# A change to a kernel

A Trainium2 kernel in Tile. Each change is traced through the code before it is run; then its result is given, and at the end why.

## The inputs

From the reference program:

~~~python
D_MODEL = 1024
BATCH = 1
SEQ = 512
DEPTH = 2
HEAD_DIM = 64
A_Q_HEADS = 8
A_KV_HEADS = 2
A_GROUP = A_Q_HEADS // A_KV_HEADS
WINDOW = 128
BLOCK = 128
B_HEADS = 8
A_WIDTH = A_Q_HEADS * HEAD_DIM
A_KV_WIDTH = A_KV_HEADS * HEAD_DIM
B_WIDTH = B_HEADS * HEAD_DIM
ATTN_WIDTH = A_WIDTH + B_WIDTH
ATTN_SPLITS = (A_WIDTH, A_KV_WIDTH, A_KV_WIDTH, B_WIDTH, B_WIDTH, B_WIDTH, B_HEADS, ATTN_WIDTH)
ATTN_IN = sum(ATTN_SPLITS)
REL_BUCKETS = 32
REL_MAX_EXACT = 16
REL_MAX_DIST = 128
LRU_WIDTH = D_MODEL
LRU_BLOCKS = 8
LRU_BLOCK_W = LRU_WIDTH // LRU_BLOCKS
CONV_WIDTH = 4
LRU_C = 8.0
N_ATTN_LAYERS = (DEPTH + 1) // 2
N_LRU_LAYERS = DEPTH // 2
EPS = 1e-6
NSA_HEADS = 8
NSA_GROUPS = 2
NSA_HPG = NSA_HEADS // NSA_GROUPS
CMP_LEN = 32
CMP_STRIDE = 16
CMP_HIDDEN = 256
SEL_BLK = 64
N_SEL = 16
WINDOW_2 = 512
DSA_HEADS = 8
DSA_KV_RANK = 128
IDX_HEADS = 8
IDX_DIM = 64
DSA_TOPK = 256
DIFF_HEADS = 8
DIFF_DIM = 64
D_FF = 4 * D_MODEL
NUM_BUCKETS = 32
MAX_DISTANCE = 128
def setup_inputs(seed=0):
    out = dict(first_inputs(seed))
    for name, value in second_inputs(seed + 1).items():
        if name != "x":
            out[name + "_2"] = value
    return out
def setup_inputs(seed=0):
    import zlib
    import numpy as np
    out = dict(_drawn_inputs(seed))
    spreads = {}
    factors = {'rel_bias': 8.0,
     'norm_g': 6.516,
     'ada_b': 2.855,
     'attn_sinks': 8.0,
     'attn_b_f': 3.394,
     'lru_conv_b': 4.838,
     'lru_b_a': 8.0,
     'lru_b_x': 8.0,
     'ada_b_2': 3.618,
     'nsa_pe_k_2': 8.0,
     'nsa_w1_k_2': 3.467,
     'nsa_w2_k_2': 3.543,
     'dsa_kv_norm_2': 8.0,
     'diff_subln_2': 8.0}
    for name, (base, spread) in spreads.items():
        noise = np.random.default_rng([zlib.crc32(name.encode()), seed]).standard_normal(out[name].shape)
        drawn = base * np.exp(spread * noise) if base else spread * noise
        out[name] = __import__('jax').numpy.asarray(drawn.astype(out[name].dtype))
    for name, factor in factors.items():
        out[name] = (out[name] * factor).astype(out[name].dtype)
    return out
~~~

## The kernel

This version passes the check below. Parts that the changes do not touch are left out, as marked.

~~~python
import math
from contextlib import ExitStack
import numpy as np
import concourse.bass as bass
import concourse.tile as tile
from concourse import mybir
from concourse._compat import with_exitstack
F32 = mybir.dt.float32
F32R = mybir.dt.float32r
AF = mybir.ActivationFunctionType
OP = mybir.AluOpType
AX = mybir.AxisListType
PSUM = bass.MemoryType.PSUM
DRAM = bass.MemoryType.DRAM
D = 1024
S = 512
KC = D // 128
NB = S // 128
# ... lines 19 to 28 left out
    return ((a, a + n),)
def _pair(base, j):
    return _t(base + j * 64, 64) + _t(base + (j + 4) * 64, 64)
def _weave(w, a):
    out, used = [], 0
    for i, x in enumerate(w):
        out.append(x)
        want = -(-(i + 1) * len(a) // len(w))
# ... lines 37 to 42 stand in the diff
    src, b = _ada_src(s)
    return [("c", src, _t(b + j * 128) + _t(b + D + j * 128), (s, j, k)) for j in range(KC) for k in range(2)]
def _ada_row(s):
    src, b = _ada_src(s)
    return [("r", src, _t(b + 2 * D + q * 256, 256), (s, q, k)) for q in range(4) for k in range(2)]
def _w(src, *tiles):
    return [("w", src, t, None) for t in tiles]
def _cols(src, start, n):
    return _w(src, *[_t(start + 128 * i) for i in range(n)])
def _tm(src, *groups):
    return [("t", src, g, k) for g in groups for k in range(2)]
def _out(src, k0, c, scale=None):
    return [("o", src, (k0 + g, half), scale) for half in range(2) for g in range(0, c, 2)]
def _mlp(l, s):
    items, k = [], 0
    for n, c in enumerate(MLP_CHUNKS):
        last = n == len(MLP_CHUNKS) - 1
        items += _cols(f"mlp_w1_2/{l}", 128 * k, c) + _out(f"mlp_w2_2/{l}", k, c, s if last else None)
        k += c
    return items
def _items():
    w = "attn_w_in/0"
    first = sum((_pair(0, j) for j in range(4)), ()) + _t(512, 256)
    c = _ada_cols(0)
    it = []
    for j in range(KC):
        it += c[2 * j:2 * j + 2] + [("k", w, first, j)]
    w0 = _tm(w, _t(2304, 8) + _t(1792, 252), _t(2044, 260)) + _cols(w, 1280, 4) + _cols(w, 768, 4)
# ... lines 71 to 77 stand in the diff
    w2 += _cols(w, 512, 2) + _cols(w, 768, 1) + _cols(w, 1024, 1)
    w2 += [("n", f"nsa_w1_{n}_2/0", (k, 4), 256) for n in "kv" for k in range(0, 16, 4)]
# ... lines 80 to 96 stand in the diff
    if kind == "o":
        return 2 * 512
    if kind == "n":
        return p[1] * extra
    return {"w": KC, "k": 1}.get(kind, KC // 2) * sum(b - a for a, b in p)
ITEMS = _items()
VECS = [("c", 8), ("c2", 8), ("ng", 16), ("adab", 6 * 16), ("cw", 32), ("cb", 8), ("ba", 8), ("bx", 8), ("lam", 8),
        ("fg", 8), ("lng", 32), ("lnb", 32), ("sub", 1), ("pek", 16), ("pev", 16), ("w2k", 128), ("w2v", 128)]
ROWS = [("fg", 1024), ("lng", 4096), ("lnb", 4096), ("gate", 6144), ("sink", 8), ("bf", 8), ("kvn", 128), ("lam", 256)]
# ... lines 106 to 112 left out
VOFF, NV = _offsets(VECS)
# ... lines 114 to 139 left out
def _arrays(i):
    def mat(src):
        name, l = src.split("/")
# ... lines 143 to 145 left out
    for kind, src, p, extra in ITEMS:
        if src == "uk_uv":
            a = np.concatenate([i["dsa_w_uk_2"][0].reshape(128, 512), i["dsa_w_uv_2"][0].reshape(128, 512)], axis=1)
        elif kind == "o":
            m = mat(src)
            if src.startswith(("attn", "ev")):
                m = m[swap]
            k, half = p
            a = m[k * 128:k * 128 + 256, half * 512:half * 512 + 512].reshape(2, 128, 512).transpose(1, 0, 2)
        elif kind == "n":
            a = mat(src)[p[0] * 128:(p[0] + p[1]) * 128].reshape(p[1], 128, extra).transpose(1, 0, 2)
        else:
            m = np.concatenate([mat(src)[:, a:b] for a, b in p], axis=1)
            a = m.reshape(KC, 128, m.shape[1]).transpose(1, 0, 2)
# ... lines 160 to 196 left out
def tile_two_blocks(ctx: ExitStack, tc: tile.TileContext, A: dict, out: bass.AP, dbg=None):
    nc = tc.nc
    V, ACT, G, PE = nc.vector, nc.scalar, nc.gpsimd, nc.tensor
    ctx.enter_context(tc.manual_schedule())
    sb = ctx.enter_context(tc.tile_pool(name="sb", bufs=1))
    pp = ctx.enter_context(tc.tile_pool(name="pp", bufs=1, space=PSUM))
    dr = ctx.enter_context(tc.tile_pool(name="dr", bufs=1, space=DRAM))
    count = [0]
    def tl(shape, tag, bufs=1, dt=F32):
        count[0] += 1
        return sb.tile(shape, dt, tag=tag, bufs=bufs, name=f"{tag}_{count[0]}")
    NPS = {"A": 4, "B": 2, "C": 2}
    def pt_(tag):
        count[0] += 1
        return pp.tile([128, 512], F32, tag=tag, bufs=NPS[tag], name=f"ps{tag}_{count[0]}")
    def buf(k, dt=F32):
        return tl([128, KC, S], f"P{k}", 1, dt)
    def new_h(k):
        return buf(k, F32R), buf(k + 1, F32R)
    def show(name, ap):
        if dbg is not None and name in dbg:
# ... lines 218 to 226 left out
    def vc(name, a=0, n=None):
        o, w = VOFF[name]
        return vec[:, o + a:o + (w if n is None else a + n)]
# ... lines 230 to 243 left out
    def small(n, tag="sm", bufs=8):
        return tl([128, n], f"{tag}{n}", bufs)
    def rsqrt(o, v):
        n = v.shape[-1]
        G.tensor_tensor(o, v, half_neg.to_broadcast([128, n]) if n > 1 else half_neg, OP.pow)
# ... lines 249 to 255 left out
    for it in ITEMS:
# ... lines 257 to 262 left out
    st = {"loaded": 0, "proc": 0, "acc": None, "go": False}
    raw, hl = {}, {}
    ready, released, done = [], set(), [False] * len(ITEMS)
# ... lines 266 to 280 left out
    def split(i):
        w = _width(ITEMS[i])
        kind, src, p, s = ITEMS[i]
# ... lines 284 to 292 left out
    def flush():
        while pend:
            pend.pop(0)()
    def ada(i):
        kind, src, p, (s, j, kh) = ITEMS[i]
# ... lines 298 to 314 left out
        if kind == "c":
            if j == 0:
                ada_col[s] = tl([128, 2, 8], "adac", 4)
            def fin():
                ps = pt_("C")
                for q in range(2):
                    PE.matmul(ps[:, q:q + 1], acc[:, q * 128:q * 128 + 128], ones[:, 0:1], start=True, stop=True)
                V.tensor_copy(ada_col[s][:, :, j], ps[:, 0:2])
        else:
# ... lines 324 to 326 left out
            def fin():
                ps = pt_("C")
                PE.matmul(ps[:, :256], ones, acc, start=True, stop=True)
                g = grow[s][:, j * 256:j * 256 + 256]
                V.scalar_tensor_tensor(g, ps[:, :256], 0.0 if s < 2 else 1.0, g, OP.add, OP.add)
# ... lines 332 to 346 left out
    class Weight:
        def __init__(self, i):
            self.i = i
            w = _width(ITEMS[i])
            if is_w[i]:
                k = {"w": KC, "t": 4, "o": 2, "k": 6}[ITEMS[i][0]]
# ... lines 353 to 357 left out
    def process():
        i = st["proc"]
        load()
        assert st["loaded"] > i and can(i), (i, ITEMS[i])
        if ITEMS[i][0] in "cr":
            ada(i)
            done[i] = True
        else:
            if is_w[i]:
                split(i)
                done[i] = True
            ready.append(i)
        st["proc"] = i + 1
        load()
    def ahead():
        while st["go"] and st["proc"] < len(ITEMS) and len(ready) < LOOK and st["loaded"] > st["proc"] and can(st["proc"]):
            process()
    def get():
        while not ready:
            process()
        w = Weight(ready.pop(0))
        ahead()
        return w
    def rel(w):
        if is_w[w.i]:
            released.add(word[w.i])
        else:
            done[w.i] = True
            load()
        ahead()
    def mm3(ps, lh, ll, rh, rl, start, stop):
        PE.matmul(ps, lh, rh, start=start, stop=False)
        PE.matmul(ps, lh, rl, start=False, stop=False)
        PE.matmul(ps, ll, rh, start=False, stop=stop)
    def fm_k(ps, w, h, k, t0=0, n=S):
        mm3(ps[:, t0:t0 + n], w.h[:, k, :], w.l[:, k, :], h[0][:, k, t0:t0 + n], h[1][:, k, t0:t0 + n], k == 0, k == KC - 1)
    def tm_half(ps, w, n, h, tb, kh):
        t = slice(tb * 128, tb * 128 + 128)
        for k in range(4):
            mm3(ps[:, :n], h[0][:, 4 * kh + k, t], h[1][:, 4 * kh + k, t], w.h[:, k, :n], w.l[:, k, :n],
                k + kh == 0, k + kh == 4)
    late, defer = [], []
    def run_late():
        while late:
            late.pop(0)()
    def run_deferred(n=None):
        for _ in range(len(defer) if n is None else n):
            defer.pop(0)()
    def fm_steps(h, ev):
        box = {}
        def a():
            n = len(defer)
# ... lines 410 to 416 stand in the diff
            rel(box["w"])
            late.append(lambda: ev(box["ps"]))
        return [a, b]
    def tm_steps(h, n, ev):
        box = {}
        def step(tb):
            def f():
                nd = len(defer)
                if tb == 0:
                    box["w"] = [get(), get()]
                ps = pt_("A")
                for kh in range(2):
                    tm_half(ps, box["w"][kh], n, h, tb, kh)
                    if tb == NB - 1:
                        rel(box["w"][kh])
                run_deferred(nd)
                late.append(lambda: ev(tb, ps))
# ... lines 434 to 442 left out
    def copy_to(dst, scale=None):
        def ev(ps):
            if scale is None:
                ACT.copy(dst, ps)
            else:
                ACT.mul(dst, ps, scale)
        return ev
    def rms(src, dst, eps):
        ss, v, rs = small(1), small(1), small(1)
        ACT.activation(dst, src, AF.Square, accum_out=ss)
# ... lines 453 to 468 stand in the diff
                    PE.transpose(ps[:, q * 256 + t * 128:q * 256 + t * 128 + 128],
                                 n[:, 2 * half + t, (2 * b + q) * 128:(2 * b + q) * 128 + 128], ident)
            for q in range(2):
                c = 2 * b + q
                f = tl([128, 512], "h32", 3)
                t = slice(half * 256, half * 256 + 256)
                ACT.activation(f[:, :256], ps[:, q * 256:q * 256 + 256], AF.Identity, bias=bc[:, c:c + 1], scale=sc[:, c:c + 1])
                if q == 0:
                    V.tensor_copy(h[0][:, c, t], f[:, :256])
                else:
                    ACT.copy(h[0][:, c, t], f[:, :256])
                V.tensor_tensor(h[1][:, c, t], f[:, :256], h[0].bitcast(F32)[:, c, t], OP.subtract)
# ... lines 481 to 483 left out
    def mod_cols(s, g, b=None):
        o, _ = VOFF["adab"]
        ab = vec[:, o + 16 * s:o + 16 * s + 16].rearrange("p (a b) -> p a b", a=2)
        t = tl([128, 2, 8], "adat", 2)
        V.tensor_tensor(t, ada_col[s], ab, OP.add)
        sc = tl([128, 2, 8], "modc", 2)
        V.tensor_scalar(sc[:, 1, :], t[:, 1, :], 1.0, None, OP.add)
        if b is None:
            V.tensor_copy(sc[:, 0, :], t[:, 0, :])
        else:
            u = small(8)
            V.tensor_tensor(u, sc[:, 1, :], b, OP.mult)
# ... lines 496 to 540 stand in the diff
        V.tensor_tensor(t, ps, grow[s][:, f], OP.mult)
        if alpha is None:
            V.tensor_tensor(x[:, tb, f], x[:, tb, f], t, OP.add)
        else:
            V.scalar_tensor_tensor(x[:, tb, f], x[:, tb, f], alpha, t, OP.mult, OP.add)
    def out_steps(s, y, k0, alpha):
        box = {}
        def step(half, tb):
            f, t = slice(half * 512, half * 512 + 512), slice(tb * 128, tb * 128 + 128)
            def go():
                if tb == 0:
                    box[half] = [get(), get()]
                ps = pt_("A")
                for k in range(4):
                    w = box[half][k // 2]
                    mm3(ps, y[0][:, k0 + k, t], y[1][:, k0 + k, t], w.h[:, k % 2, :], w.l[:, k % 2, :], k == 0, k == 3)
                    if tb == NB - 1 and k % 2:
                        rel(w)
                late.append(lambda: accumulate(s, tb, f, ps, alpha))
            return go
        return [step(half, tb) for half in range(2) for tb in range(NB)]
    def out_chunk(s, y, c, alpha):
        for half in range(2):
            pss = [pt_("A") for _ in range(NB)]
            for g in range(0, c, 2):
                w = get()
                for tb in range(NB):
                    t = slice(tb * 128, tb * 128 + 128)
                    for k in range(2):
                        mm3(pss[tb], y[0][:, g + k, t], y[1][:, g + k, t], w.h[:, k, :], w.l[:, k, :], g + k == 0, g + k == c - 1)
# ... lines 571 to 593 stand in the diff
        G.dma_start(t, row_ap(name, k * D, D))
        return t
    def affine(g, b):
        for tb in range(NB):
            G.tensor_tensor(x[:, tb, :], x[:, tb, :], g, OP.mult)
            if b is not None:
                G.tensor_tensor(x[:, tb, :], x[:, tb, :], b, OP.add)
    brow = [dr.tile([8, BAND], F32, name="brow0"), dr.tile([16, BL], F32, name="brow1")]
    brep = [dr.tile([8, 128, BAND], F32, name="brep0"), dr.tile([16, 128, BL], F32, name="brep1")]
    def bias_rows():
        oh, bsb = erow[0:33, 0:BAND + BL], erow[0:16, BAND + BL:2 * (BAND + BL)]
        parts = []
        for c0, n, o, w in ((0, 8, 0, BAND), (8, 16, BAND, 512), (8, 16, BAND + 512, BL - 512)):
            ps = pt_("A")
            PE.matmul(ps[:n, :w], tab[:, c0:c0 + n], oh[:, o:o + w], start=True, stop=True)
            parts.append((bsb[:n, o:o + w], ps[:n, :w]))
        def rest():
            for d, ps in parts:
                ACT.copy(d, ps)
            G.dma_start(brow[0], bsb[:8, :BAND])
            G.dma_start(brow[1], bsb[:16, BAND:])
        return rest
    def replicate(k):
        r0, w = brow[k][0:1, :], (BAND, BL)[k]
        G.dma_start(brep[k], bass.AP(tensor=r0.tensor, offset=r0.offset, ap=[[w, 8 + 8 * k], [0, 128], [1, w]]))
    def bias_pair(ha, hb, n=512):
        t = tl([128, 2, 512], "bias", 2)
        for k, h in enumerate((ha, hb)):
            b, w = (brep[0][h], BAND) if h < 8 else (brep[1][h - 8], BL)
            G.dma_start(t[:, k, :n], bass.AP(tensor=b.tensor, offset=b.offset + 127, ap=[[w - 1, 128], [1, n]]))
        return t
    def pipeline(units, fill=(), need=None):
        fill, n = list(fill), len(units)
        total, taken = len(fill), 0
        def pop(upto):
            nonlocal taken
            while taken < min(upto, total):
# ... lines 631 to 651 left out
        while taken < total:
# ... lines 653 to 655 left out
        PE.matmul(ps, q, k, start=True, stop=True)
# ... lines 657 to 665 left out
        ps = pt_("B")
# ... lines 667 to 669 left out
    def unit(segs, pv_blocks, coef=None, before=None, sums=None, finish=None):
# ... lines 671 to 684 left out
        def n_():
# ... lines 686 to 707 left out
    def dense_unit(qbs, q, k, v, before, pvo, coef=None, first=True, last=True, finish=None):
# ... lines 709 to 741 left out
        ps = pt_("B")
# ... lines 743 to 745 left out
        V.scalar_tensor_tensor(col0[:, 1, j:j + 1], ps[:, 1:2], one_b[:, j:j + 1], vc("ng", j, 1), OP.add, OP.mult)
# ... lines 747 to 754 left out
    held = []
# ... lines 756 to 796 left out
        ps = pt_("B")
        for tb in range(NB):
# ... lines 799 to 802 left out
    def ev_f(tb, ps):
        V.tensor_tensor(ftok[:, tb, :], ps[:, 0:8], bfrow, OP.add)
        ACT.copy(bv[:, tb, 0:252], ps[:, 8:260])
# ... lines 806 to 823 left out
    def forget_sums():
        softplus_neg(nlogf.rearrange("p a b -> p (a b)"), ftok.rearrange("p a b -> p (a b)"), 32)
        def sums():
# ... lines 827 to 846 left out
    def stage(j):
        def fin():
            ACT.copy(fa[:, j, :], pvs[j])
        return fin
    units = []
    for j in range(4):
        bt = {}
        def before(z, segs, j=j, bt=bt):
# ... lines 855 to 859 left out
        def sums(segs, m, l, j=j):
# ... lines 861 to 882 left out
    fill.append(forget_sums)
# ... lines 884 to 890 left out
    for j in range(4):
        fbt = {}
        def before(z, segs, j=j, fbt=fbt):
            if not fbt:
                t = tl([128, 2, 512], "bias", 2)
                G.dma_start(t, bass.AP(tensor=frow[0:1, :].tensor, offset=frow[0:1, :].offset + 2 * j * S,
                                       ap=[[0, 128], [S, 2], [1, S]]))
                fbt[0] = t
            for g in segs:
                b, o, n, qb = g["b"], g["o"], g["n"], g["qb"]
                G.tensor_scalar(z[:, b, o:o + n], fbt[0][:, b, :n], 1.0, nftot[:, qb, 2 * j + b:2 * j + b + 1], OP.mult, OP.add)
                G.tensor_tensor(z[:, b, o + n - 128:o + n], z[:, b, o + n - 128:o + n], cm, OP.add)
                g["bias"] = z[:, b, o:o + n]
        for qbs in QGROUPS:
            units.append(dense_unit(qbs, bq[:, j, :], bk[:, j, :], lambda b, kb, j=j: bv[:, kb, 128 * j + 64 * b:128 * j + 64 * b + 64],
# ... lines 906 to 908 left out
    def gated(c):
        def f():
            if not y:
                y.extend(new_h(0))
            t = tl([128, 512], "h32", 3)
# ... lines 914 to 917 left out
    for c in range(KC):
# ... lines 919 to 926 left out
    n1 = tl([128, NB, D], "acc")
    h = new_h(2)
    wax = [tl([128, 8, 128], "pt", 2) for _ in range(2)]
    for k in range(2):
        G.dma_start(wax[k].rearrange("p a b -> p (a b)"), A["lruw"][:, k * 1024:k * 1024 + 1024])
    sp4 = tl([128, 8], "sp4")
    softplus_neg(sp4, vc("lam"), 8)
    V.tensor_scalar(sp4, sp4, -4.0, None, OP.mult)
    hb = tl([128, 16], "hb")
    V.tensor_scalar(hb, vc("ba", 0, 16), 0.5, None, OP.mult)
    L = {}
    def lru_front(c):
        def ev(ps):
            if not L:
                L["hs"], t = buf(0), buf(1)
                L["a"], L["w"] = t[:, 0:4, :], t[:, 4:8, :]
                a = tl([128, NB, D], "acc")
                L["gx"] = a[:, 0:2, :].rearrange("p a b -> p (a b)").rearrange("p (t c) -> p t c", t=4)
            xp = tl([128, D], "z", 4)
            V.memset(xp[:, 0:3], 0.0)
            ACT.copy(xp[:, 3:515], ps)
            xc = tl([128, 512], "h32", 3)
            V.tensor_scalar(xc, xp[:, 3:515], vc("cw", 24 + c, 1), vc("cb", c, 1), OP.mult, OP.add)
            for j in range(3):
                V.scalar_tensor_tensor(xc, xp[:, j:j + 512], vc("cw", 8 * j + c, 1), xc, OP.mult, OP.add)
            def rest():
                pr, pi = pt_("B"), pt_("B")
                PE.matmul(pr, wax[0][:, c, :], xc, start=True, stop=True)
                PE.matmul(pi, wax[1][:, c, :], xc, start=True, stop=True)
                rt, t = xp[:, 512:1024], xp[:, 0:512]
                a, w, gx = (L[n][:, c % 4, :] for n in ("a", "w", "gx"))
                ACT.activation(rt, pr, AF.Tanh, bias=hb[:, c:c + 1], scale=0.5)
                it = tl([128, 512], "h32", 3)
                ACT.activation(it, pi, AF.Tanh, bias=hb[:, 8 + c:9 + c], scale=0.5)
                ACT.activation(t, rt, AF.Tanh, bias=sp4[:, c:c + 1], scale=sp4[:, c:c + 1])
                ACT.activation(a, rt, AF.Exp, bias=sp4[:, c:c + 1], scale=sp4[:, c:c + 1])
                V.scalar_tensor_tensor(gx, it, 1.0, xc, OP.add, OP.mult)
                ACT.activation(it, a, AF.Square)
                V.scalar_tensor_tensor(w, it, 1.0, t, OP.add, OP.mult)
            defer.append(rest)
        return ev
    def lru_scan(c4):
        def f():
            for c in range(c4, c4 + 4):
                ACT.activation(L["w"][:, c % 4, :], L["w"][:, c % 4, :], AF.Sqrt, scale=-0.25)
            for c in range(c4, c4 + 4):
# ... lines 973 to 985 stand in the diff
            lru_scan(0)()
        b()
        run_late()
    def lru_gate(c):
        def ev(ps):
            th = tl([128, 512], "h32", 3)
            ACT.activation(th, ps, AF.Tanh, scale=0.5)
            V.scalar_tensor_tensor(th, th, 1.0, ps, OP.add, OP.mult)
            V.scalar_tensor_tensor(L["hs"][:, c, :], L["hs"][:, c, :], 0.5, th, OP.mult, OP.mult)
        return ev
    for c in range(KC):
        a, b = fm_steps(h, lru_gate(c))
        a()
        if c == 0:
            lru_scan(4)()
        b()
        if c == KC - 1:
            y = new_h(2)
            for k in range(KC - 1):
                split_to(y, k, L["hs"][:, k, :])
        run_late()
    split_to(y, KC - 1, L["hs"][:, KC - 1, :])
    run(out_steps(1, y, 0, None))
    h = new_h(0)
# ... lines 1010 to 1015 left out
    def ev_first(tb, ps):
# ... lines 1017 to 1022 left out
        ACT.activation(gt[:, tb, :], ps[:, 200:224], AF.Tanh, scale=0.5)
        b6, mv, v = small(6), small(2), small(1)
# ... lines 1025 to 1028 left out
        rs = small(1)
        rsqrt(rs, v)
        V.scalar_tensor_tensor(ik2[:, 1, :], ps[:, 72:200], rs, kvn, OP.mult, OP.mult)
        def tr():
            pb = pt_("B")
            for q in range(2):
                PE.transpose(pb[:, q * 128:q * 128 + 128], ik2[:, q, :], ident)
            ACT.copy(ikT[:, tb * 128:tb * 128 + 128], pb[:, 0:128])
            ACT.copy(ckT[:, tb * 128:tb * 128 + 128], pb[:, 128:256])
        defer.append(tr)
    def iq_to(j):
        def ev(ps):
            if not B2:
# ... lines 1042 to 1059 stand in the diff
    nq, dq = fa[:, 0:4, :], fa[:, 4:8, :]
    iq, kh_ = fb[:, 0:4, :], fb[:, 4:8, :]
    V.tensor_scalar(gt, gt, 0.5, 0.5, OP.mult, OP.add)
    fm_group(h, [iq_to(2), iq_to(3)])
    ac = tl([128, NB, D], "acc")
    vh = ac[:, 0:2, :].rearrange("p a b -> p (a b)").rearrange("p (t c) -> p t c", t=NB)
    iscr = ac[:, 2:4, :].rearrange("p a b -> p (a b)")
    isc = {1: iscr[:, 0:256], 2: iscr[:, 256:640], 3: iscr[:, 640:1152]}
    rounds = []
    def top_round(qb, last):
        def f():
            m8 = small(8)
# ... lines 1072 to 1076 left out
    def index_steps():
        def step(qb, jp):
            n = 128 * qb + 128
            def f():
                pss = [pt_("A"), pt_("A")]
                for b in range(2):
                    qk(pss[b][:, :n], iq[halves(b), jp, qb * 128:qb * 128 + 128], ikT[halves(b), 0:n])
                def after():
                    for b in range(2):
                        t = tl([128, 512], "h32", 3)
                        ACT.activation(t[:, :n], pss[b][:, :n], AF.Relu)
# ... lines 1088 to 1092 left out
                    if jp == 3:
                        V.tensor_tensor(isc[qb][:, n - 128:n], isc[qb][:, n - 128:n], cm, OP.subtract)
                        for r in range(TOPK // 8):
                            rounds.append(top_round(qb, r == TOPK // 8 - 1))
                late.append(after)
            return f
        return [step(qb, jp) for qb in (3, 2, 1) for jp in range(4)]
    def top(n):
        for _ in range(min(n, len(rounds))):
            rounds.pop(0)()
    xw = {}
    def ev_window(name):
        def ev(ps):
# ... lines 1106 to 1110 left out
            for g in range(2):
                for a in range(2):
                    src = z[:, g, 16 * a:16 * a + 496].rearrange("p (n r t) -> p r n t", r=8, t=2)[:, :, :, 0]
                    G.tensor_tensor(xw[name][:, 8 * a:8 * a + 8, g, :], src,
                                    vc("pe" + name, 8 * a, 8)[:, :, None].to_broadcast([128, 8, NCMP]), OP.add)
        return ev
    idx = index_steps()
    for k, ev in enumerate((ev_window("k"), ev_window("v"), copy_to(ksT), copy_to(kwT))):
# ... lines 1119 to 1129 left out
    def compress(name):
        pss = [pt_("A"), pt_("A")]
# ... lines 1132 to 1148 left out
        ACT.activation(t, t, AF.Tanh, scale=math.sqrt(2.0 / math.pi))
        if name == "k":
            V.scalar_tensor_tensor(u, t, 1.0, u, OP.add, OP.mult)
            def fin():
                ps = pt_("C")
                for g in range(2):
                    for mt in range(2):
                        PE.matmul(ps[halves(g), 0:NCMP], vc("w2k", 64 * mt, 64), u[:, mt, g * NCMP:g * NCMP + NCMP],
                                  start=mt == 0, stop=mt == 1)
                V.tensor_scalar(kcT[:, 0:NCMP], ps[:, 0:NCMP], 0.5, None, OP.mult)
        else:
# ... lines 1160 to 1165 left out
            def fin():
                ps = pt_("C")
                for g in range(2):
                    for mt in range(2):
                        PE.matmul(ps[:, 64 * g:64 * g + 64], hv[:, mt, g].rearrange("p a b -> p (a b)"), vc("w2v", 64 * mt, 64),
                                  start=mt == 0, stop=mt == 1)
                V.tensor_scalar(vcr.rearrange("p a b -> p (a b)"), ps[:, 0:128], 0.5, None, OP.mult)
# ... lines 1173 to 1191 left out
        ps = pt_("A")
        PE.matmul(ps, ukv[:, jp * 128:jp * 128 + 128], ckT, start=True, stop=True)
        ACT.copy(kh_[:, jp, :], ps)
    for tb in range(NB):
        ps = pt_("A")
# ... lines 1197 to 1203 left out
    def compressed(qb):
        def f():
            t = slice(qb * 128, qb * 128 + 128)
            pss = [pt_("A"), pt_("A")]
# ... lines 1208 to 1210 left out
            def after():
# ... lines 1212 to 1227 left out
                def fin():
                    pb = pt_("B")
                    for b in range(2):
                        PE.transpose(pb[:, b * 128:b * 128 + 128], zt[:, 0, b * 128:b * 128 + 128], ident)
                    ACT.copy(pct[:, :, t], pb[:, 0:256].rearrange("p (a b) -> p a b", a=2))
                defer.append(fin)
            late.append(after)
# ... lines 1235 to 1239 left out
    run_deferred()
    y = []
    def finish_plain(c):
        def fin():
            if not y:
                y.extend(new_h(0))
            ACT.copy(y[0][:, c, :], pvs[c])
            V.tensor_tensor(y[1][:, c, :], pvs[c], y[0].bitcast(F32)[:, c, :], OP.subtract)
        return fin
    pvs.clear()
    units = []
    for hp in range(4):
        before = causal_bias(8 + hp, 12 + hp)
# ... lines 1253 to 1269 left out
        for qbs in QGROUPS:
            units.append(dense_unit(qbs, nq[:, hp, :], ksT, lambda b, kb: vs[:, kb, 64 * b:64 * b + 64], before, pvo, coef(1), qbs == QGROUPS[0], False))
            units.append(dense_unit(qbs, nq[:, hp, :], kwT, lambda b, kb: vw[:, kb, 64 * b:64 * b + 64], before, pvo, coef(2), False, False,
                                    tail(qbs)))
    tops = []
    while rounds:
        tops.append(rounds.pop(0))
    pipeline(units, tops)
    units = []
    for j in range(4):
        bt = {}
        def before(z, segs, j=j, bt=bt):
            if not bt:
                bt[0] = bias_pair(16 + 2 * j, 17 + 2 * j)
            for g in segs:
                b, o, n, qb = g["b"], g["o"], g["n"], g["qb"]
                g["bias"] = bt[0][:, b, 512 - n:512]
                if qb:
                    G.tensor_tensor(z[:, b, o:o + n], g["bias"], isc[qb], OP.add)
                    g["bias"] = z[:, b, o:o + n]
        for qbs in QGROUPS:
            units.append(dense_unit(qbs, dq[:, j, :], kh_[:, j, :], lambda b, kb, j=j: vh[:, kb, 128 * j + 64 * b:128 * j + 64 * b + 64],
                                    before, lambda b, qb, j=j: pv_out(4 + j, b, qb),
                                    finish=finish_plain(4 + j) if qbs == QGROUPS[-1] else None))
# ... lines 1294 to 1303 stand in the diff
                if not F:
                    F.extend(new_h(kf))
                t = tl([128, 512], "h32", 3)
                ACT.activation(t, ps, AF.Relu)
# ... lines 1308 to 1322 stand in the diff
            if not D4:
# ... lines 1324 to 1338 stand in the diff
    ac = tl([128, NB, D], "acc")
    for j in range(4):
        run(tm_steps(h, 256, lambda tb, ps, j=j: (ACT.copy if tb % 2 else V.tensor_copy)(ac[:, tb, 256 * j:256 * j + 256], ps[:, :256])))
    lbuf = tl([128, 512], "h32", 3)
    lrow = lbuf[:, 0:256].rearrange("p (a b) -> p a b", a=4)
    G.dma_start(lrow.rearrange("p a b -> p (a b)"), row_ap("lam", 0, 256))
    lsum = tl([128, 4], "lsum")
    for k in range(2):
        V.scalar_tensor_tensor(lbuf[:, 256 + 64 * k:320 + 64 * k], lrow[:, 2 * k, :], 1.0, lrow[:, 2 * k + 1, :], OP.mult, OP.mult,
                               accum_out=lsum[:, k:k + 1])
# ... lines 1349 to 1353 left out
    V.tensor_scalar(subc, vc("sub"), 1.0 - LAMBDA_INIT, None, OP.mult)
    pvs.clear()
    def diff_unit(hd, qbs, before, split_steps):
        u = {}
        segs = []
        for b in range(2):
            o = 0
            for qb in qbs:
                n = 128 * qb + 128
                segs.append(dict(b=b, o=o, n=n, qb=qb))
# ... lines 1364 to 1368 left out
        def s_():
            u["ps"] = [pt_("A"), pt_("A")]
# ... lines 1371 to 1374 left out
        def m_():
            u["m"], u["l"] = small(2 * m, "sg"), small(2 * m, "sg")
            softmax_front(segs, u["z"], u["ps"], u["m"], u["l"])
        def n_():
            r = small(2 * m, "sg")
# ... lines 1380 to 1382 left out
            for i in range(m):
                c = slice(segs[i]["o"], segs[i]["o"] + segs[i]["n"])
# ... lines 1385 to 1389 left out
        def v_():
            if hd not in pvs:
                pvs[hd] = pt_("C")
# ... lines 1393 to 1397 left out
            if qbs == QGROUPS[0]:
                run_deferred()
            if qbs == QGROUPS[-1]:
                ps = pvs[hd]
                o = tl([128, 512], "h32", 3)
                ss = small(4, "sg")
                for q in range(NB):
                    ACT.activation(o[:, q * 128:q * 128 + 128], ps[:, q * 128:q * 128 + 128], AF.Square, accum_out=ss[:, q:q + 1])
                V.tensor_scalar(ss, ss, 1.0 / 128, 1e-5, OP.mult, OP.add)
                rs = small(4, "sg")
                rsqrt(rs, ss)
                V.tensor_tensor(o.rearrange("p (a b) -> p a b", a=NB), ps.rearrange("p (a b) -> p a b", a=NB),
                                rs[:, :, None].to_broadcast([128, NB, 128]), OP.mult)
                def fin():
                    pb = pt_("B")
                    for q in range(NB):
                        PE.transpose(pb[:, q * 128:q * 128 + 128], o[:, q * 128:q * 128 + 128], ident)
                    ACT.activation(fa[:, hd, :], pb, AF.Identity, scale=subc)
                defer.append(fin)
        u.update(P=p_, S=s_, M=m_, N=n_, T=t_, V=v_)
        return u
    y = []
    def staged(c):
        def f():
            if not y:
                y.extend(new_h(2))
# ... lines 1424 to 1427 left out
        before = causal_bias(8 + 2 * hd, 9 + 2 * hd)
        units += [diff_unit(hd, qbs, before, None) for qbs in QGROUPS]
    fill = []
    for hd in range(2, 8):
        fill += fm_steps(h, qk_to(hd, "q", -0.125)) + fm_steps(h, qk_to(hd, "k", None))
    fill += [staged(c) for c in range(4)] + out_steps(4, y, 0, ALPHA)
    pipeline(units, fill)
    run_deferred()
# ... lines 1436 to 1439 left out
    def last_fin(tb, sums):
# ... lines 1441 to 1443 left out
        nm, ss, v, rs = small(1), small(1), small(1), small(1)
        V.scalar_tensor_tensor(nm, sums[:, 0:1], sums[:, 1:2], mneg, OP.add, OP.mult)
        junk = tl([128, D], "z", 4)
        ACT.activation(junk, xt, AF.Square, bias=nm, accum_out=ss)
        V.scalar_tensor_tensor(xt, xt, nm, last_rows[0], OP.add, OP.mult)
        V.tensor_scalar(v, ss, 1.0 / D, 1e-5, OP.mult, OP.add)
        rsqrt(rs, v)
        for q in range(2):
# ... lines 1452 to 1458 stand in the diff
    nc = bacc.Bacc("TRN2", target_bir_lowering=False, num_devices=1)
    aps = {n: nc.dram_tensor(f"in_{n}", s, F32, kind="ExternalInput").ap() for n, s in shapes.items()}
    o = nc.dram_tensor("out_0", (S, D), F32, kind="ExternalOutput").ap()
    return nc, aps, o
def kernel(**inputs):
    from concourse.bass_utils import run_bass_kernel_spmd
    arrays = {n: np.ascontiguousarray(a) for n, a in _arrays({n: np.asarray(a) for n, a in inputs.items()}).items()}
# ... lines 1466 to 1470 left out
~~~

## The check

Each version is built for the chip and then run in the instruction-level simulator with its race detector on. The run must end, and the outputs must be finite and agree with the reference within bounds. A version can fail by a data race, a semaphore race, a deadlock, NaN or inf, wrong values, a read of memory that it has not written, or a refusal by the build. The simulator fills memory that was never written with NaN and refuses most reads of bytes that still belong to an earlier tile. Tile gives a tile its slot at its first write; tiles of one tag take their slots in the order in which the code first writes them, while other ready work may be reordered; a deadlock over slots is found when the kernel is built. The race detector takes semaphore waits and drains, with what follows from them, as order. Queue order serves between TensorE's matmuls and transposes, except in the row-tile case below; on another engine it does not order a compute instruction's write after an earlier compute instruction's read, whatever the distance. It also counts as data races, when nothing orders them, two engines on one PSUM bank and 32-partition quadrant, reads included; two matmuls from different row tiles of one tiling mode into one bank and quadrant; and two Pool instructions in which different Q7 cores both read or both write the same 16 partitions, the cores being counted from each operand's start partition. A wait on an engine's compute instruction covers its earlier compute instructions. Most reads of SBUF or PSUM bytes last written under another tensor's name are refused, padding included.

## Change 1, to the kernel above

~~~diff
--- before.py
+++ after.py
@@ -37,6 +37,8 @@
         out += a[used:want]
         used = want
     return out + a[used:]
+def _after(n, w, a):
+    return w[:n] + _weave(w[n:], a)
 def _ada_src(s):
     return (f"ada_w/{s}", 0) if s < 2 else (f"ada_w_2/{(s - 2) // 2}", 3 * D * (s % 2))
 def _ada_cols(s):
@@ -71,7 +73,7 @@
     w0 += _w(w, *[_pair(2312, j) for j in range(4)]) + _cols(w, 2824, 4)
     it += _weave(w0, _ada_row(0) + _ada_cols(1) + _ada_cols(2)[:8])
     it += _out("attn_w_out/0", 0, 4) + _out("attn_w_out/0", 4, 4, 0)
-    it += _weave(_cols("lru_w_in/0", 0, 16), _ada_row(1) + _ada_cols(2)[8:])
+    it += _after(4, _cols("lru_w_in/0", 0, 16), _ada_row(1) + _ada_cols(2)[8:])
     it += _out("lru_w_out/0", 0, 4) + _out("lru_w_out/0", 4, 4, 1)
     w = "ev_w_in_2/0"
     w2 = _tm(w, _t(2456, 72) + _t(1816, 128) + _t(1280, 24)) + _cols(w, 1944, 4)
@@ -80,17 +82,17 @@
     w2 += _tm(w, _t(896, 128) + _t(1152, 128))
     w2 += [("n", "uk_uv", (0, 1), 1024)]
     w2 += _w(w, *[_pair(0, j) for j in range(4)]) + _cols(w, 1304, 4)
-    it += _weave(w2, _ada_row(2) + _ada_cols(3))
+    it += _after(4, w2, _ada_row(2) + _ada_cols(3))
     it += _out("ev_w_out_2/0", 0, 4) + _out("ev_w_out_2/0", 4, 4, 2)
     m = _mlp(0, 3)
-    it += _weave(m[:8], _ada_row(3)) + _weave(m[8:-4], _ada_cols(4) + _ada_cols(5)) + m[-4:]
+    it += _after(4, m[:8], _ada_row(3)) + _weave(m[8:-4], _ada_cols(4) + _ada_cols(5)) + m[-4:]
     w = "od_w_in_2/0"
     qk = [[_t(128 * h), _t(1024 + 128 * h)] for h in range(8)]
     w4 = _w(w, *(qk[0] + qk[1])) + _tm(w, *[_t(2048 + 256 * j, 256) for j in range(4)]) + _w(w, *sum(qk[2:], []))
-    it += _weave(w4, _ada_row(4))
+    it += _after(4, w4, _ada_row(4))
     it += _out("od_w_out_2/0", 0, 4) + _out("od_w_out_2/0", 4, 4, 4)
     m = _mlp(1, 5)
-    it += _weave(m[:8], _ada_row(5)) + m[8:]
+    it += _after(4, m[:8], _ada_row(5)) + m[8:]
     return it
 def _width(it):
     kind, src, p, extra = it
@@ -410,7 +412,7 @@
             box["w"], box["ps"] = get(), pt_("A")
             for k in range(4):
                 fm_k(box["ps"], box["w"], h, k)
-            run_deferred(n)
+            run_deferred(min(n, 2))
         def b():
             for k in range(4, KC):
                 fm_k(box["ps"], box["w"], h, k)
@@ -453,16 +455,25 @@
         V.tensor_scalar(v, ss, 1.0 / D, eps, OP.mult, OP.add)
         rsqrt(rs, v)
         V.tensor_scalar(dst, src, rs, None, OP.mult)
+    def std(o, ss, eps):
+        v = small(1)
+        G.tensor_scalar(v, ss, 1.0 / D, eps, OP.mult, OP.add)
+        rsqrt(o, v)
     def layer_norm(src, sums):
-        nm, ss, v, rs = small(1), small(1), small(1), small(1)
+        nm, ss, rs = small(1), small(1), small(1)
         V.scalar_tensor_tensor(nm, sums[:, 0:1], sums[:, 1:2], mneg, OP.add, OP.mult)
         junk = tl([128, D], "z", 4)
         ACT.activation(junk, src, AF.Square, bias=nm, accum_out=ss)
-        V.tensor_scalar(v, ss, 1.0 / D, 1e-5, OP.mult, OP.add)
-        rsqrt(rs, v)
-        V.tensor_scalar(src, src, nm, rs, OP.add, OP.mult)
-    def to_h(half, n, sc, bc, h):
-        for b in range(4):
+        std(rs, ss, 1e-5)
+        return lambda: V.tensor_scalar(src, src, nm, rs, OP.add, OP.mult)
+    def rms_to(dst, src, eps):
+        ss, rs = small(1), small(1)
+        junk = tl([128, D], "z", 4)
+        ACT.activation(junk, src, AF.Square, accum_out=ss)
+        std(rs, ss, eps)
+        return lambda: V.tensor_scalar(dst, src, rs, None, OP.mult)
+    def to_h(half, n, sc, bc, h, bs=range(4)):
+        for b in bs:
             ps = pt_("B")
             for q in range(2):
                 for t in range(2):
@@ -496,45 +507,6 @@
             V.tensor_tensor(sc[:, 0, :], t[:, 0, :], u, OP.add)
         V.tensor_tensor(sc[:, 1, :], sc[:, 1, :], g, OP.mult)
         return sc[:, 1, :], sc[:, 0, :]
-    def opening(s, n, h, g, b, pieces):
-        box = {}
-        def a():
-            flush()
-            box["m"] = mod_cols(s, g, b)
-            to_h(0, n, *box["m"], h)
-        def rest():
-            ws, pss = {}, {}
-            for half in range(2):
-                if half:
-                    to_h(1, n, *box["m"], h)
-                i = 0
-                while i < len(pieces):
-                    if pieces[i][0] == "tm":
-                        n_, e = pieces[i][1]
-                        if half == 0:
-                            ws[i] = [get(), get()]
-                        for tb in (2 * half, 2 * half + 1):
-                            ps = pt_("A")
-                            for kh in range(2):
-                                tm_half(ps, ws[i][kh], n_, h, tb, kh)
-                                if tb == NB - 1:
-                                    rel(ws[i][kh])
-                            e(tb, ps)
-                        i += 1
-                        continue
-                    js = [j for j in (i, i + 1) if j < len(pieces) and pieces[j][0] == "fm"]
-                    if half == 0:
-                        for j in js:
-                            ws[j], pss[j] = get(), pt_("A")
-                    for k in range(KC):
-                        for j in js:
-                            fm_k(pss[j], ws[j], h, k, half * 256, 256)
-                    if half:
-                        for j in js:
-                            rel(ws[j])
-                            pieces[j][1](pss[j])
-                    i += len(js)
-        return a, rest
     def accumulate(s, tb, f, ps, alpha):
         flush()
         t = tl([128, 512], "h32", 3)
@@ -571,23 +543,87 @@
                 rel(w)
             for tb in range(NB):
                 accumulate(s, tb, slice(half * 512, half * 512 + 512), pss[tb], alpha)
-    def out_last(y, k0, fin, mid=None):
+    def last_product(ws, y, k0, tb, half, sums, free):
+        f, t = slice(half * 512, half * 512 + 512), slice(tb * 128, tb * 128 + 128)
+        ps = pt_("A")
+        for k in range(4):
+            w = ws[2 * half + k // 2]
+            mm3(ps, y[0][:, k0 + k, t], y[1][:, k0 + k, t], w.h[:, k % 2, :], w.l[:, k % 2, :], k == 0, k == 3)
+            if free and k % 2:
+                rel(w)
+        V.tensor_tensor_reduce(x[:, tb, f], ps, x[:, tb, f], scale=1.0, scalar=0.0, op0=OP.add, op1=OP.add,
+                               accum_out=sums[:, half:half + 1])
+    def boundary(y, k0, norm, s, n, g, b, h, pieces):
+        flush()
+        m = mod_cols(s, g, b)
+        ws = [get() for _ in range(4)]
+        st["go"] = False
+        sums = [small(2) for _ in range(NB)]
+        after = {}
+        def prod(tb, half):
+            last_product(ws, y, k0, tb, half, sums[tb], tb == NB - 1)
+            if half:
+                after[tb] = norm(tb, sums[tb])
+        def prep(k):
+            while len(ready) < k:
+                process()
+        prod(0, 0)
+        prod(0, 1)
+        prod(1, 0)
+        after[0]()
+        prod(1, 1)
+        prod(2, 0)
+        after[1]()
+        prod(3, 0)
+        to_h(0, n, *m, h, (0, 1))
+        prep(1)
+        prod(2, 1)
+        to_h(0, n, *m, h, (2, 3))
+        prep(2)
+        after[2]()
+        prod(3, 1)
+        groups, i = [], 0
+        while i < len(pieces):
+            c = 1 if pieces[i][0] == "tm" else 2
+            groups.append((pieces[i][0], pieces[i:i + c]))
+            i += c
+        wss, pss = [], {}
+        for q, (kind, ps_) in enumerate(groups):
+            wss.append([get(), get()])
+            if q == 0:
+                prep(1)
+                after[3]()
+                prep(2)
+            group_half(kind, wss[q], pss.setdefault(q, []), [e for _, e in ps_], h, 0)
+            to_h(1, n, *m, h, (2 * q, 2 * q + 1))
+        st["go"] = True
+        for q, (kind, ps_) in enumerate(groups):
+            group_half(kind, wss[q], pss[q], [e for _, e in ps_], h, 1)
+    def group_half(kind, ws, pss, evs, h, half):
+        if kind == "tm":
+            n_, e = evs[0]
+            for tb in (2 * half, 2 * half + 1):
+                ps = pt_("A")
+                for kh in range(2):
+                    tm_half(ps, ws[kh], n_, h, tb, kh)
+                    if tb == NB - 1:
+                        rel(ws[kh])
+                e(tb, ps)
+            return
+        if not half:
+            pss += [pt_("A") for _ in ws]
+        for j, w in enumerate(ws):
+            for k in range(KC):
+                fm_k(pss[j], w, h, k, half * 256, 256)
+            if half:
+                rel(w)
+                evs[j](pss[j])
+    def out_last(y, k0, fin):
         ws = [get() for _ in range(4)]
         for tb in range(NB):
-            t = slice(tb * 128, tb * 128 + 128)
             sums = small(2)
             for half in range(2):
-                f = slice(half * 512, half * 512 + 512)
-                ps = pt_("A")
-                for k in range(4):
-                    w = ws[2 * half + k // 2]
-                    mm3(ps, y[0][:, k0 + k, t], y[1][:, k0 + k, t], w.h[:, k % 2, :], w.l[:, k % 2, :], k == 0, k == 3)
-                    if tb == NB - 1 and k % 2:
-                        rel(w)
-                V.tensor_tensor_reduce(x[:, tb, f], ps, x[:, tb, f], scale=1.0, scalar=0.0, op0=OP.add, op1=OP.add,
-                                       accum_out=sums[:, half:half + 1])
-                if tb == NB - 1 and half == 0 and mid is not None:
-                    mid()
+                last_product(ws, y, k0, tb, half, sums, tb == NB - 1)
             fin(tb, sums)
     def row(name, k):
         t = tl([128, D], "bias", 2)
@@ -973,13 +1009,10 @@
                 V.tensor_tensor(L["gx"][:, c % 4, :], L["gx"][:, c % 4, :], L["w"][:, c % 4, :], OP.mult)
                 V.tensor_tensor_scan(L["hs"][:, c, :], L["a"][:, c % 4, :], L["gx"][:, c % 4, :], 0.0, OP.mult, OP.add)
         return f
-    op_a, op_b = opening(1, n1, h, vc("ng", 8, 8), None, [("fm", lru_front(0)), ("fm", lru_front(1))])
-    def fin(tb, sums):
-        rms(x[:, tb, :], n1[:, tb, :], 1e-6)
-    out_last(y, 4, fin, op_a)
-    op_b()
+    boundary(y, 4, lambda tb, sums: rms_to(n1[:, tb, :], x[:, tb, :], 1e-6), 1, n1, vc("ng", 8, 8), None, h,
+             [("fm", lru_front(c)) for c in range(4)])
     show("x1", x.rearrange("p a b -> p (a b)"))
-    for c in range(2, KC):
+    for c in range(4, KC):
         a, b = fm_steps(h, lru_front(c))
         a()
         if c == 4:
@@ -1042,18 +1075,8 @@
                 B2["fa"], B2["fb"] = buf(2), buf(3)
             ACT.copy(B2["fb"][:, j, :], ps)
         return ev
-    op_a, op_b = opening(2, x, h, vc("fg"), None, [("tm", (224, ev_first)), ("fm", iq_to(0)), ("fm", iq_to(1))])
-    def fin(tb, sums):
-        rms_in_place(tb)
-    def rms_in_place(tb):
-        ss, v, rs = small(1), small(1), small(1)
-        junk = tl([128, D], "z", 4)
-        ACT.activation(junk, x[:, tb, :], AF.Square, accum_out=ss)
-        V.tensor_scalar(v, ss, 1.0 / D, 1e-6, OP.mult, OP.add)
-        rsqrt(rs, v)
-        V.tensor_scalar(x[:, tb, :], x[:, tb, :], rs, None, OP.mult)
-    out_last(y, 4, fin, op_a)
-    op_b()
+    boundary(y, 4, lambda tb, sums: rms_to(x[:, tb, :], x[:, tb, :], 1e-6), 2, x, vc("fg"), None, h,
+             [("tm", (224, ev_first)), ("fm", iq_to(0)), ("fm", iq_to(1))])
     affine(row("fg", 0), None)
     show("x3", x.rearrange("p a b -> p (a b)"))
     fa, fb = B2["fa"], B2["fb"]
@@ -1294,10 +1317,10 @@
     pipeline(units, out_steps(2, y, 0, ALPHA))
     show("y2h", y[0].bitcast(F32).rearrange("p a b -> p (a b)"))
     def ln_fin(tb, sums):
-        layer_norm(x[:, tb, :], sums)
+        return layer_norm(x[:, tb, :], sums)
     def ln_cols(k):
         return vc("lng", 8 * k, 8), vc("lnb", 8 * k, 8)
-    def mlp(s, k, kh, kf, y, fin, nxt):
+    def mlp(s, k, kh, kf, y):
         h, F = new_h(kh), []
         def ev_f(c):
             def ev(ps):
@@ -1308,15 +1331,13 @@
                 V.tensor_tensor(t, t, t, OP.mult)
                 split_to(F, c, t)
             return ev
-        op_a, op_b = opening(s, x, h, *ln_cols(k), [("fm", ev_f(c)) for c in range(4)])
-        out_last(y, 4, ln_fin, op_a)
-        op_b()
+        boundary(y, 4, ln_fin, s, x, *ln_cols(k), h, [("fm", ev_f(c)) for c in range(4)])
         affine(row("lng", k), row("lnb", k))
         for n, c in enumerate(MLP_CHUNKS):
             fm_group(h, [ev_f(t) for t in range(4 if n == 0 else 0, c)])
             if n < len(MLP_CHUNKS) - 1:
                 out_chunk(s, F, c, ALPHA if n == 0 else None)
-        out_last(F, 0, fin, nxt)
+        return F
     D4 = {}
     def qk_to(c, which, scale):
         def ev(ps):
@@ -1324,15 +1345,10 @@
                 D4["q"], D4["k"] = buf(0), buf(1)
             copy_to(D4[which][:, c, :], scale)(ps)
         return ev
-    h4 = {}
-    def op4_a():
-        h4["h"] = new_h(2)
-        h4["a"], h4["b"] = opening(4, x, h4["h"], *ln_cols(1), [("fm", qk_to(0, "q", -0.125)), ("fm", qk_to(0, "k", None)),
-                                                                ("fm", qk_to(1, "q", -0.125)), ("fm", qk_to(1, "k", None))])
-        h4["a"]()
-    mlp(3, 0, 2, 0, y, ln_fin, op4_a)
-    h = h4["h"]
-    h4["b"]()
+    y = mlp(3, 0, 2, 0, y)
+    h = new_h(2)
+    boundary(y, 0, ln_fin, 4, x, *ln_cols(1), h, [("fm", qk_to(0, "q", -0.125)), ("fm", qk_to(0, "k", None)),
+                                                  ("fm", qk_to(1, "q", -0.125)), ("fm", qk_to(1, "k", None))])
     affine(row("lng", 1), row("lnb", 1))
     show("x5", x.rearrange("p a b -> p (a b)"))
     fa, fb = D4["q"], D4["k"]
@@ -1452,7 +1468,8 @@
             f = slice(q * 512, q * 512 + 512)
             V.scalar_tensor_tensor(xt[:, f], xt[:, f], rs, last_rows[1][:, f], OP.mult, OP.add)
             nc.sync.dma_start(out[tb * 128:tb * 128 + 128, f], xt[:, f])
-    mlp(5, 2, 0, 2, y, last_fin, None)
+    y = mlp(5, 2, 0, 2, y)
+    out_last(y, 0, last_fin)
 _OUT = (1, S, D)
 def _build(shapes):
     import concourse.bacc as bacc
~~~

### Trace

1. The diff in order:
- `_after(n, w, a)` is new. Six item sequences now keep the first 4 weight items free of ada items.
- `fm_steps.a` runs `run_deferred(min(n, 2))` instead of `run_deferred(n)`.
- `std` moves the `v` arithmetic to Pool. `layer_norm` and `rms_to` return a closure. They use tags `sm1` and `z`.
- `to_h` takes a list of channel pairs (PSUM tag B, `h32`).
- `opening` is removed.
- `last_product`, `boundary` and `group_half` are new (PSUM tag A, `ws`, `sums`, `st["go"]`, `prep`). `out_last` is rewritten over `last_product`.
- The LRU boundary now takes four `lru_front` pieces instead of two, and the remaining loop starts at `c = 4`.
- The second attention boundary keeps one tm piece and two fm pieces.
- `mlp` returns `F`. The layer 4 boundary runs outside `mlp`, and `out_last(y, 0, last_fin)` closes the kernel.

2. Item order. `_after(4, w, a)` gives `w[:4] + _weave(w[4:], a)`. For `w2` the first four are the two `t` items of the 224-wide group and two `w` columns. These match the gets of `("tm", ...)`, `("fm", iq_to(0))` and `("fm", iq_to(1))`: 2 + 2. For lru, four columns match four pieces. The relative order of the weight items is unchanged, so each `get()` returns the expected matrix. Every ada item still precedes the later out items. `mod_cols(2, ...)` needs `_ada_cols(2)[8:]`, which lies before the `lru_w_out` items that `out_steps(1, ...)` has already popped, and `flush()` runs first. That closes the order question.

3. Is every half product done once and every norm applied once? The calls are (0,0), (0,1), (1,0), after 0, (1,1), (2,0), after 1, (3,0), `to_h(0)` pairs 0 and 1, (2,1), pairs 2 and 3, after 2, (3,1), and after 3 inside q = 0. That is eight products. `to_h(0, ...)` needs tokens 0 to 255, hence `after[0]` and `after[1]`, both run earlier. `to_h(1, ...)` needs tb 2 and 3, and `after[3]()` precedes it. The pairs `(2 * q, 2 * q + 1)` for q = 0, 1 cover 0 to 3, since both piece lists form two groups. Releases happen at tb = 3: the half 0 weights at (3,0), the half 1 weights at (3,1). But (2,1) runs after (3,0); does it read a freed weight? It reads `ws[2]` and `ws[3]`, not `ws[0]` or `ws[1]`. Closed.

4. PSUM tag A, 4 slots. Each product tile is read by its `tensor_tensor_reduce` in the same call. Four fm pieces then hold `pss` of 2 + 2 = 4 tiles between the halves, exactly 4. In the second half, `lru_front.ev` takes no A tile. In the tm case, two tiles are held by the fm group and the tm tiles are consumed by `e(tb, ps)`; 2 + 1 fits. Tag B tiles in `to_h` are read at once.

5. New operands. `G.tensor_scalar(v, ss, ...)` is Pool on SBUF. `ss` is written by `ACT.activation(..., accum_out=ss)` before it. The closure reads `nm` and `rs`, both written in `norm`. `sm1` has 8 buffers, and at most one `after` is outstanding while the next norm makes 4 tiles. No Pool instruction touches PSUM here.

6. LRU boundary, second half. The pieces are `lru_front(c) for c in range(4)`. `group_half(..., 1)` runs for each weight `fm_k`, `rel(w)` and `evs[j](pss[j])`. The event is `lru_front(c).ev`. It writes `xp = tl([128, D], "z", 4)` and `xc = tl([128, 512], "h32", 3)` with `V.tensor_scalar(xc, ...)` and three taps, then does `defer.append(rest)`. `rest` is where `xc` is last read: `PE.matmul(pr, wax[0][:, c, :], xc, ...)`, the second matmul, and `V.scalar_tensor_tensor(gx, it, 1.0, xc, ...)`.

7. Counting by hand in that loop:
- c = 0: xc0 takes h32 slot 0, xp0 takes z slot 0, and `defer` has 1.
- c = 1: xc1 takes slot 1, and `defer` has 2.
- c = 2: xc2 takes slot 2, and `defer` has 3.
- c = 3: xp3 takes the fourth z slot, which fits. xc3 needs a fourth h32 slot; the tag has 3.

The question is whether some deferred `rest` runs before xc3's first write and frees slot 0. `boundary` and `group_half` call neither `run_deferred` nor `run_late`. `rel(w)` goes to `load()` and `ahead()`, then `process()`, whose printed body calls `split` and `ada`. `ada`'s `fin` functions belong to the `pend` list that `flush` drains, which is a separate list from `defer`. The left-out parts of `split` and `ada` are not printed, but the printed callers of `defer` are the fm and tm steps, `diff_unit` and final `run_deferred()` calls. The first such call after this boundary is in the loop `for c in range(4, KC)`, in `a()`, after all four events.

8. Could reordering save it? `tc.manual_schedule()` is in force, and tiles of one tag are first written in code order. The write of xc3 waits for the readers of xc0. Those readers come in `rest` of c = 0, traced later. Its VectorE read of xc0 is behind the xc3 write on the same strict FIFO queue. The Trainium skill, PSUM page, states that the VectorE queue is strict FIFO. `rest` also asks for another h32 tile, `it`, before it can finish reading xc0, while all three slots belong to xc0, xc1 and xc2. A cycle therefore exists even if xc3 were set aside.

9. Did the earlier code meet the same count? It passed two pieces: xc0 and xc1 held, slot 2 free for `it`. The next `fm_steps` `a()` ran both `rest` functions before xc2 was made. That fits 3 slots. The move to four pieces and the cap `min(n, 2)` raise the held count without altering `"h32", 3`. With the cap, c = 4 would also begin with two unfinished `rest` functions.

10. Remaining boundaries. In `mlp`, `ev_f` consumes its h32 tile at once in `split_to`, so four pieces are harmless there. `F` in bufs 0 and 1 feeds the layer 4 boundary while the new `h` takes 2 and 3. `mlp(5, 2, 0, 2, y)` mirrors this. `iq_to` writes fb at once. `prep` asserts `can(i)`, whose text is left out; the held weights there are at most four, as in the four-weight products. No other fault follows from the printed lines.

11. Weighing. The h32 cycle lies on every schedule, in straight-line build code. Slot waiting is resolved while building, before any simulated value exists. The forecast is that slot allocation will find a deadlock at the fourth `xc` of the LRU boundary. The uncertainty is confined to unprinted lines.

Verdict before the run: it deadlocks (chance of passing: 4 in 100).

### Result

The version deadlocked.

~~~text
DeadlockException: Deadlock detected!
Tile wraw_624_3357 (needed by I-3358, InstDMACopy from kernel.py::279) is waiting for a slot of tag 'wraw' of pool 'sb' (bufs=3); all of that tag's slots are held by wraw_606_3229, wraw_608_3237, wraw_616_3278.
Tile h32_622_3347 (needed by I-3348, InstTensorScalarPtr from kernel.py::985) is waiting for a slot of tag 'h32' of pool 'sb' (bufs=3); all of that tag's slots are held by h32_613_3245, h32_618_3283, h32_620_3315.
Tile psB_633_3391 (needed by I-3393, InstMatmult from kernel.py::991) is waiting for a slot of tag 'B' of pool 'pp' (bufs=2); all of that tag's slots are held by psB_630_3379, psB_632_3390.
If the tiles on a line above must be live at the same time, raise bufs= for their tag or give some of them another tag.
  line 1484, in kernel: with tile.TileContext(nc) as tc:
~~~

## Trying a fix

Step 7 found this fault: `h32_622` is its xc3, and `h32_613`, `h32_618`, `h32_620` are xc0 to xc2. `psB_633` waits behind the same cycle, and likely `wraw_624`. Each `rest` must run before the next event, as `fm_steps` does.

~~~diff
--- before.py
+++ after.py
@@ -617,4 +617,5 @@
                 fm_k(pss[j], w, h, k, half * 256, 256)
             if half:
+                run_deferred()
                 rel(w)
                 evs[j](pss[j])
~~~

Each `rest` is now traced before the next `xc`, so one `xc` and one `it` are live at a time and three h32 slots suffice. One `rest` remains for `c == 4`, within the cap and ahead of `lru_scan(0)`. The second boundary now runs its four `tr` closures before `iq_to(0)`, each with one B tile consumed at once. The remaining risk is another fault in the new boundaries that this deadlock hid, likely in unprinted weight handling. Chance of passing: 77 in 100.

The patched version passed the check.

The pass confirms that draining `defer` inside `group_half` cures the fault; the patched version was not run on a chip. The cause's "Each `rest` must run before the next event" is false: two may stay pending, as step 9 shows. That `wraw_624` follows from the cycle rests on left-out lines. Given up: each drained `rest` now stands on the queues before the next event, and `tr` runs inside the second boundary.

## Why change 1 failed

The rule that decides is in the check's text: tiles of one tag are first written in code order, and a deadlock over slots is found at build. Before the change, only two pieces met in the boundary, and the next `a()` drained `defer` without a cap, so two held `xc` tiles still left a slot for `it`, and every `rest` preceded the scan that reads its channel.

On a chip. The build stops while the instructions are being ordered, so no program exists and nothing reaches a chip.

The trace in hindsight. Step 7 decided it, by counting the fourth `xc` against three h32 slots; step 8 added that `it` needs a slot as well. The message does not name `it`, though its psB line fits step 8.

Step 1 is false: "Six item sequences now keep the first 4 weight items free". The diff has five `_after(4, ...)` calls.

Step 9 is false where it says that c = 4 would begin with two unfinished `rest` functions: it begins with four, and two remain after its `a()`. It did not follow those two into `lru_scan(0)`, which that same iteration calls after `a()`. With more h32 slots alone, the scan would read channels 2 and 3 of `L["w"]`, `L["a"]` and `L["gx"]` before their rests wrote them (not run). Step 10 is therefore false where it says "No other fault follows from the printed lines".

The patched version lacks this second fault too: one `rest` is left at c = 4, and `a()` runs it before the scan. Step 7 left the unprinted parts of `split` and `ada` open; the deadlock settles that nothing there released h32 in time.

To carry over. When a change raises how many events run before a deferred queue is drained, or caps each drain, count the rotating tiles every pending closure holds, including those it will request itself. Then check that each later consumer still comes after the closures that write its data.
